# A change to a kernel

A Trainium2 kernel in Tile for eight cores. Each change is traced through the code before it is run; then its result is given, and at the end why.

## The inputs

From the reference program:

~~~python
D_MODEL = 1024
BATCH = 1
SEQ = 2048
DEPTH = 1
SSM_WIDTH = 512
SSM_GROUP = 16
SSM_GROUPS = SSM_WIDTH // SSM_GROUP
SSM_STATE = 64
ATT_HEADS = 8
ATT_HEAD_DIM = 64
ATT_WIDTH = ATT_HEADS * ATT_HEAD_DIM
KV_LATENT = 128
IDX_HEADS = 4
IDX_HEAD_DIM = 64
TOPK_MAX = 256
Q_BLOCK = 128
FFN_HIDDEN = ((-(-8 * D_MODEL // 3) + 255) // 256) * 256
IN_SIZES = (SSM_WIDTH, ATT_WIDTH, KV_LATENT, IDX_HEADS * IDX_HEAD_DIM, IDX_HEAD_DIM, IDX_HEADS, D_MODEL, D_MODEL)
D_IN = sum(IN_SIZES)
EPS = 1e-6
kernel_name = "hybrid_s5_dsa_swiglu_adaln"
~~~

The reference program's inputs, by name, type and shape, before any split over the cores:

~~~text
x: bfloat16 [1, 2048, 1024]
c: bfloat16 [1, 1024]
w_mod: bfloat16 [1, 1024, 6144]
b_mod: bfloat16 [1, 6144]
norm1_g: bfloat16 [1, 1024]
w_in: bfloat16 [1, 1024, 3524]
ssm_a_re: bfloat16 [1, 32, 64]
ssm_a_im: bfloat16 [1, 32, 64]
ssm_log_dt: bfloat16 [1, 32]
ssm_b_re: bfloat16 [1, 32, 64, 16]
ssm_b_im: bfloat16 [1, 32, 64, 16]
ssm_c_re: bfloat16 [1, 32, 16, 64]
ssm_c_im: bfloat16 [1, 32, 16, 64]
ssm_d: bfloat16 [1, 512]
w_ssm_glu: bfloat16 [1, 512, 2048]
b_ssm_glu: bfloat16 [1, 2048]
kv_norm_g: bfloat16 [1, 128]
idx_k_norm_g: bfloat16 [1, 64]
w_uk: bfloat16 [1, 128, 8, 64]
w_uv: bfloat16 [1, 128, 8, 64]
w_attn_proj: bfloat16 [1, 512, 1024]
w_out: bfloat16 [1, 1024, 1024]
norm2_g: bfloat16 [1, 1024]
w_ffn_gate: bfloat16 [1, 1024, 2816]
w_ffn_up: bfloat16 [1, 1024, 2816]
w_ffn_down: bfloat16 [1, 2816, 1024]
final_g: bfloat16 [1024]
~~~

## The kernel

This version passes the check below. Parts that the changes do not touch are left out, as marked.

~~~python
import math
import numpy as np
import concourse.bass as bass
from concourse import mybir
F32 = mybir.dt.float32
BF16 = mybir.dt.bfloat16
F16 = mybir.dt.float16
ACT = mybir.ActivationFunctionType
OP = mybir.AluOpType
AX = mybir.AxisListType
CORES = ("core_a", "core_b", "hbm")
GROUPS = [list(range(8))]
EPS = 1e-6
NEG = -1.0e30
MAGIC = 12582912.0
TWO_PI = 2.0 * math.pi
D, HID, TOPK = 1024, 2816, 256
C_XS, C_Q, C_IX, C_GA = 0, 512, 1024, 1476
N_IX = 452
SPAN = 2.0 ** 13
DELTA = SPAN * 2.0 ** -31
QS = 256.0
NEG_S = -3.0 * SPAN
NIT = 18
RING = 6
def input_shard_spec():
    return {
        "w_mod": (None, None, CORES),
        "b_mod": (None, CORES),
    }
def kernel(tc, ins, outs):
    nc = tc.nc
    out = outs[0]
    vec, act, pool, pe, sp = nc.vector, nc.scalar, nc.gpsimd, nc.tensor, nc.sync
    import contextlib
    st = contextlib.ExitStack()
    with st:
        cst = st.enter_context(tc.sbuf_pool(name="cst", bufs=1))
        sml = st.enter_context(tc.sbuf_pool(name="sml", bufs=2))
        wk = st.enter_context(tc.sbuf_pool(name="wk", bufs=2))
        big = st.enter_context(tc.sbuf_pool(name="big", bufs=1))
        ring = st.enter_context(tc.sbuf_pool(name="ring", bufs=1))
        phase = contextlib.ExitStack()
        st.enter_context(phase)
        def newpool(name):
            phase.close()
            return phase.enter_context(tc.sbuf_pool(name=name, bufs=1, reuse_waits="tile"))
        er = newpool("er")
        ps = st.enter_context(tc.psum_pool(name="ps", bufs=4))
        pl = st.enter_context(tc.psum_pool(name="pl", bufs=2))
        def T(shape, dt, name, p=cst, **kw):
            return p.tile(list(shape), dt, name=name, **kw)
        def mmps(name="mm"):
            return ps.tile([128, 512], F32, name=name, tag="mm")
        def allgather(dst, src, stream=None):
            with tc.collective(replica_groups=GROUPS, shared_outs=[dst], sems=1, stream=stream) as cc:
                (r,) = cc.sems
                n = len(src.shape) - 1
                f = " ".join("abcd"[:n])
                inc = cc.remote_dma_broadcast_einops(dst, src, remote_sem=r, repeat=f"R p {f} -> S p R {f}")
                cc.wait_inc(r, inc, acquire=[dst])
        def alltoall(dst, src, stream=None):
            with tc.collective(replica_groups=GROUPS, shared_outs=[dst], sems=1, stream=stream) as cc:
                (r,) = cc.sems
                inc = cc.remote_dma_broadcast_einops(
                    dst, src, remote_sem=r, rearrange="R (S c) f -> S (R c) f", sizes={"S": 8, "R": 8})
                cc.wait_inc(r, inc, acquire=[dst])
        ET = mybir.EngineType
        start = contextlib.ExitStack()
        start.enter_context(tc.manual_schedule(engines={ET.PE, ET.Activation, ET.DVE, ET.Pool, ET.SP}))
        crw = T([8, 128], BF16, "crw")
        sp.dma_start(crw[:], ins["c"][0].rearrange("(k p) -> k p", p=128))
        wmod = T([128, 8, 768], BF16, "wmod", er, tag="w0")
        wmv = ins["w_mod"][0].rearrange("(k p) n -> p k n", p=128)
        sp.dma_start(wmod[:, 0:4], wmv[:, 0:4])
        act.dma_start(wmod[:, 4:8], wmv[:, 4:8])
        pid = sp.partition_id()
        x_sb = T([128, 2, D], BF16, "x_sb", big)
        xv = ins["x"][0].rearrange("(t j l) d -> l j t d", l=8, j=128)
        sp.dma_start(x_sb[:], xv[bass.ds(pid, 1)].rearrange("o j t d -> (o j) t d"))
        lvals = nc.inline_tensor(np.repeat(np.arange(8, dtype=np.float32)[:, None], 128, 1).reshape(8, 128, 1))
        lval = T([128, 1], F32, "lval")
        sp.dma_start(lval[:], lvals[bass.ds(pid, 1)].rearrange("o p f -> (o p) f"))
        def wview(name, c0=None, c1=None):
            v = ins[name][0]
            if c0 is not None:
                v = v[:, c0:c1]
            return v.rearrange("(k p) n -> p k n", p=128)
        wix = T([128, 8, N_IX], BF16, "wix", er)
        sp.dma_start(wix[:], wview("w_in", C_IX, C_IX + N_IX))
        idf = T([128, 128], F32, "idf")
        pool.memset(idf[:], 0.0)
        pool.affine_select(out=idf[:], in_=idf[:], compare_op=OP.not_equal, fill=1.0, base=0,
                           pattern=[[-1, 128]], channel_multiplier=1)
        mhalf = T([128, 8], F32, "mhalf")
        pool.memset(mhalf[:], -0.5)
        rows = T([46, 128], BF16, "rows")
        pool.dma_start(rows[24:30, :], ins["b_mod"][0].rearrange("(k p) -> k p", p=128))
        pool.dma_start(rows[8:16, :], ins["norm1_g"][0].rearrange("(k p) -> k p", p=128))
        pool.dma_start(rows[16:24, :], ins["norm2_g"][0].rearrange("(k p) -> k p", p=128))
        pool.dma_start(rows[30:46, :], ins["b_ssm_glu"][0].rearrange("(k p) -> k p", p=128))
        pool.dma_start(rows[0:8, :], ins["final_g"].rearrange("(k p) -> k p", p=128))
        def bcast(ap_1d, n, name):
            t = T([128, n], BF16, name)
            pool.dma_start(t[:], ap_1d.unsqueeze(0).broadcast_to([128, n]))
            return t
# ... lines 107 to 111 left out
        vec.memset(ones_f[:], 1.0)
        idh = T([128, 128], F16, "idh")
        vec.tensor_copy(idh[:], idf[:])
        ones_b = T([128, 128], BF16, "ones_b")
        vec.memset(ones_b[:], 1.0)
        ones_h = T([128, 128], F16, "ones_h")
        vec.memset(ones_h[:], 1.0)
        def rsqrt_pool(dst, src, w):
            pool.tensor_tensor(out=dst, in0=src, in1=mhalf[:, 0:w], op=OP.pow)
        tp = ps.tile([128, 512], BF16, name="tp", tag="mm")
        pe.transpose(tp[:, 0:8], crw[:, :], idb[0:8, 0:8])
        condf = T([128, 8], F32, "condf")
        act.activation(condf[:], tp[:, 0:8], ACT.Silu)
        cond2 = T([128, 8, 2], BF16, "cond2")
        vec.tensor_copy(cond2[:, :, 0], condf[:])
        vec.tensor_tensor(out=cond2[:, :, 1], in0=condf[:], in1=cond2[:, :, 0], op=OP.subtract)
        pms = []
        for kh in range(2):
            pm = pl.tile([128, 1024], F32, name="pm", tag="pb")
            for i in range(6):
                for k in range(4 * kh, 4 * kh + 4):
                    pe.matmul(pm[:, 2 * i:2 * i + 2], lhsT=wmod[:, k, 128 * i:128 * i + 128], rhs=cond2[:, k, :],
                              start=(k % 4 == 0), stop=(k % 4 == 3))
            pms.append(pm[:, 0:12].rearrange("p (i t) -> p i t", t=2))
        tp2 = ps.tile([128, 512], BF16, name="tp2", tag="mm")
        pe.transpose(tp2[:, 0:46], rows[:, :], idb[0:46, 0:46])
# ... lines 138 to 143 left out
        vec.tensor_tensor(out=m6[:, 1], in0=m6[:, 0], in1=pms[1], op=OP.add)
        vec.tensor_tensor(out=mod6[:], in0=m6[:, 1, :, 0], in1=pvec[:, 24:30], op=OP.add)
        vec.tensor_tensor(out=mod6[:], in0=mod6[:], in1=m6[:, 1, :, 1], op=OP.add)
        mod = T([128, 8, 6], F32, "mod")
        allgather(mod[:], mod6[:])
        ssv = T([128, 2], F32, "ssv")
        sq = [T([128, D], BF16, f"sq{t}", er) for t in range(2)]
        act.activation(sq[0][:], x_sb[:, 0, :], ACT.Square, accum_out=ssv[:, 0:1])
        act.activation(sq[1][:], x_sb[:, 1, :], ACT.Square, accum_out=ssv[:, 1:2])
        vec.tensor_scalar(ssv[:], ssv[:], 1.0 / D, EPS, op0=OP.mult, op1=OP.add)
        rs1 = T([128, 2], F32, "rs1")
        rsqrt_pool(rs1[:], ssv[:], 2)
        xn = T([128, 2, D], F32, "xn", er)
        for t in range(2):
            vec.tensor_scalar(xn[:, t, :], x_sb[:, t, :], rs1[:, t:t + 1], None, op0=OP.mult)
        ddB = T([128, 8, 256], F32, "ddB", er)
        pool.iota(ddB[:], pattern=[[1, 8], [8, 256]], base=-1024, channel_multiplier=-8,
                  allow_small_or_imprecise_dtypes=True)
        def wtile(name, shape, view, after=None):
            t = T(shape, BF16, name, ring, tag="w", bufs=RING)
            if after is not None:
                vec.tensor_copy(t[:, 0, 0:1], after)
            sp.dma_start(t[:], view)
            return t
        wxs = wtile("wxs", [128, 8, 512], wview("w_in", C_XS, C_XS + 512), rs1[:, 0:1])
        wq = wtile("wq", [128, 8, 512], wview("w_in", C_Q, C_Q + 512), rs1[:, 0:1])
        wuk = T([128, 512], BF16, "wuk", er)
        sp.dma_start(wuk[:], ins["w_uk"][0].rearrange("c h d -> c (h d)"))
        wuv = T([128, 512], BF16, "wuv", big)
        sp.dma_start(wuv[:], ins["w_uv"][0].rearrange("c h d -> c (h d)"))
        pidg = pool.partition_id()
        def mine(name, pat):
            v = ins[name][0].rearrange("(g s) " + pat + " -> s g " + pat, s=8)
            return v[bass.ds(pidg, 1)].rearrange("o g " + pat + " -> (o g) " + pat)
        rws = T([12, 128], BF16, "rws")
        crow = T([64, 2, 2, 64], BF16, "crow")
# ... lines 180 to 185 left out
        pool.dma_start(rws[4:8, :].rearrange("g (h p) -> g h p", h=2), dim_)
        dv = ins["ssm_d"][0].rearrange("(g s c) -> s g c", s=8, c=16)[bass.ds(pidg, 1)].rearrange("o g c -> (o g) c")
        pool.dma_start(rws[8:12, :].rearrange("g (l c) -> g l c", l=8), dv.unsqueeze(1).broadcast_to([4, 8, 16]))
        ldv = ins["ssm_log_dt"][0].rearrange("(g s) -> s g", s=8)[bass.ds(pidg, 1)]
        pool.dma_start(ldt[:], ldv.broadcast_to([128, 4]))
        for h in range(2):
            for bt, nm in ((br, "ssm_b_re"), (bi, "ssm_b_im")):
                pool.dma_start(bt[64 * h:64 * h + 64], mine(nm, "p c").rearrange("g p c -> p g c"))
        for i, nm in enumerate(("ssm_c_re", "ssm_c_im")):
            for g in range(4):
                pool.dma_start(crow[16 * g:16 * g + 16, i, 0, :], mine(nm, "c p")[g])
# ... lines 197 to 200 left out
        vec.scalar_tensor_tensor(out=a1[:], in0=scale1, scalar=1.0, in1=pvec[:, 8:16], op0=OP.add, op1=OP.mult)
        gkm = T([128, 1], F32, "gkm")
        vec.tensor_reduce(out=gkm[:], in_=gk[:], axis=AX.X, op=OP.max, apply_absolute_value=True)
        uh = T([128, 8, 256], BF16, "uh", big)
        ul = T([128, 8, 256], BF16, "ul", er)
        pts_ = [pl.tile([128, 1024], F32, name="pix", tag="pb") for _ in range(2)]
        trs = {}
        def xtrans(k):
            tx = mmps("tx")
            for k2 in range(2):
                for t in range(2):
                    pe.transpose(tx[:, 256 * k2 + 128 * t:256 * k2 + 128 * t + 128], xn[:, t, 128 * (k + k2):128 * (k + k2) + 128], idf[:])
                trs[k + k2] = tx[:, 256 * k2:256 * k2 + 256]
        def proj(k):
            for t in range(2):
                for i, u in enumerate((uh, ul)):
                    pe.matmul(pts_[t][:, 0:N_IX], lhsT=u[:, k, 128 * t:128 * t + 128], rhs=wix[:, k, :],
                              start=(k == 0 and i == 0), stop=(k == 7 and i == 1))
# ... lines 219 to 235 left out
        for t in range(2):
# ... lines 237 to 239 left out
            vec.scalar_tensor_tensor(out=kn[:], in0=pt[:, 384:448], scalar=r2_[:, t, 1:2], in1=gk[:], op0=OP.mult, op1=OP.mult)
            kc = T([128, 128], F16, f"kc{t}", sml)
            vec.tensor_copy(kc[:, 0:64], kn[:])
            vec.tensor_tensor(out=kc[:, 64:128], in0=kn[:], in1=kc[:, 0:64], op=OP.subtract)
            th = ps.tile([128, 1024], F16, name="th", tag="mm")
            pe.transpose(th[:, 0:128], kvs[:, 512 + 128 * t:640 + 128 * t], idh[:])
            pe.transpose(th[:, 128:256], kc[:], idh[:])
            act.copy(kvs[:].rearrange("p (a t q) -> p a t q", a=3, t=2)[:, 0:2, t, :],
                     th[:, 0:256].rearrange("p (a q) -> p a q", a=2))
        kv = T([128, 8, 768], F16, "kv", big)
        allgather(kv[:], kvs[:])
        cT = kv[:, :, 0:256]
        KT = kv[:, :, 256:512]
        cN = kv[:, :, 512:768].rearrange("p r (t c) -> p r t c", t=2)
        start.close()
        tc.no_sync_barrier()
        qhT = T([128, 4, 256], F16, "qhT", big)
        qlT = T([128, 4, 256], F16, "qlT", big)
        wrow = T([128, 2, 4], F32, "wrow")
        L0 = T([128, 2], F32, "L0")
        for t in range(2):
            sb = T([128, 260], F32, "ixsb", er, bufs=2)
            act.copy(sb[:, 0:256], pts_[t][:, 128:384])
            act.copy(sb[:, 256:260], pts_[t][:, 448:452])
            sq2 = T([128, 256], F32, "sq2", er)
            act.activation(sq2[:], sb[:, 0:256], ACT.Square)
            s6 = T([128, 4], F32, "s6", sml)
# ... lines 267 to 271 left out
            vec.scalar_tensor_tensor(out=qn[:], in0=sb[:, 0:256].rearrange("p (h d) -> p h d", d=64), scalar=QS,
                                     in1=r6[:].unsqueeze(2).broadcast_to([128, 4, 64]), op0=OP.mult, op1=OP.mult)
            qh = T([128, 4, 2, 64], F16, "qh", sml)
            vec.tensor_copy(qh[:, :, 0, :], qn[:])
            vec.tensor_copy(qh[:, :, 1, :], qh[:, :, 0, :])
            qlo = T([128, 4, 2, 64], F16, "qlo", sml)
            vec.tensor_tensor(out=qlo[:, :, 0, :], in0=qn[:], in1=qh[:, :, 0, :], op=OP.subtract)
            vec.tensor_copy(qlo[:, :, 1, :], qlo[:, :, 0, :])
            wa = T([128, 4], F32, "wa", sml)
            vec.tensor_tensor(out=wa[:], in0=s6[:], in1=r6[:], op=OP.mult)
            vec.tensor_tensor(out=wa[:], in0=wa[:], in1=sb[:, 256:260], op=OP.mult)
            wsum = T([128, 1], F32, "wsum", sml)
            vec.tensor_reduce(out=wsum[:], in_=wa[:], axis=AX.X, op=OP.add, apply_absolute_value=True)
            vec.tensor_scalar(wsum[:], wsum[:], gkm[:, 0:1], 8.5, op0=OP.mult, op1=OP.mult)
            vec.tensor_scalar(wsum[:], wsum[:], 1e-30, None, op0=OP.add)
            vec.reciprocal(wsum[:], wsum[:])
            vec.tensor_scalar(wrow[:, t, :], wa[:], wsum[:, 0:1], SPAN / QS, op0=OP.mult, op1=OP.mult)
            wn = T([128, 4], F32, "wn", sml)
            vec.tensor_scalar(wn[:], wrow[:, t, :], 0.0, None, op0=OP.min)
            lo = T([128, 1], F32, "lo", sml)
            vec.tensor_reduce(out=lo[:], in_=wn[:], axis=AX.X, op=OP.add)
            vec.tensor_scalar(lo[:], lo[:], gkm[:, 0:1], 8.02 * QS, op0=OP.mult, op1=OP.mult)
            vec.tensor_scalar(L0[:, t:t + 1], lo[:], -(2.0 ** -10) * SPAN, None, op0=OP.add)
            th = ps.tile([128, 1024], F16, name="thq", tag="mm")
            for h in range(4):
                pe.transpose(th[:, 128 * h:128 * h + 128], qh[:, h].rearrange("p a b -> p (a b)"), idh[:])
                pe.transpose(th[:, 512 + 128 * h:640 + 128 * h], qlo[:, h].rearrange("p a b -> p (a b)"), idh[:])
            vec.tensor_copy(qhT[:, :, 128 * t:128 * t + 128], th[:, 0:512].rearrange("p (h q) -> p h q", h=4))
            act.copy(qlT[:, :, 128 * t:128 * t + 128], th[:, 512:1024].rearrange("p (h q) -> p h q", h=4))
        wg = [wtile(f"wg{i}", [128, 8, 512], wview("w_in", C_GA + 512 * i, C_GA + 512 * (i + 1)), qlT[:, 0, 0:1]) for i in range(4)]
        wglu = [wtile(f"wglu{i}", [128, 2, 2048], wview("w_ssm_glu")[:, 2 * i:2 * i + 2, :]) for i in range(2)]
        wgv, wuv_ = wview("w_ffn_gate"), wview("w_ffn_up")
        wdv = ins["w_ffn_down"][0].rearrange("(k p) n -> p k n", p=128)
        accA = T([128, 8, 128], F32, "accA", big)
        accB = T([128, 8, 256], F32, "accB", big, tag="accB")
        lvA = T([128, 1], F32, "lvA")
        vec.tensor_scalar(lvA[:], lval[:], -1024.0, None, op0=OP.add)
        ddd = T([128, 8, 128], F32, "ddd", er)
        for acc, n, lv, off in ((accA, 128, lvA, 1024.0), (accB, 256, lval, 0.0)):
            vec.tensor_scalar(acc[:], ddB[:, :, 0:n], lv[:, 0:1], NEG_S, op0=OP.is_gt, op1=OP.mult)
            dst = ddd if n == 128 else ddB
            vec.tensor_scalar(dst[:], ddB[:, :, 0:n], off, -DELTA, op0=OP.add, op1=OP.mult)
            vec.tensor_tensor(out=acc[:], in0=acc[:], in1=dst[:], op=OP.add)
        ptab = nc.inline_tensor(np.repeat((2.0 ** -np.arange(NIT + 1, dtype=np.float32))[None], 128, 0))
        pw2 = T([128, NIT + 1], F32, "pw2")
        sp.dma_start(pw2[:], ptab[:, :])
        idx9 = T([128, 9], F32, "idx9")
        pool.iota(idx9[:], pattern=[[1, 9]], base=0, channel_multiplier=0, allow_small_or_imprecise_dtypes=True)
        a2 = T([128, 8], F32, "a2")
        vec.scalar_tensor_tensor(out=a2[:], in0=scale2, scalar=1.0, in1=pvec[:, 16:24], op0=OP.add, op1=OP.mult)
        xst = T([128, 4, 256], BF16, "xst", er)
        for gp in range(2):
            px = mmps("px")
            for g2 in range(2):
                g = 2 * gp + g2
                for k in range(8):
                    pe.matmul(px[:, 256 * g2:256 * g2 + 256], lhsT=wxs[:, k, 128 * g:128 * g + 128], rhs=uh[:, k, :], start=(k == 0), stop=(k == 7))
            act.copy(xst[:, 2 * gp:2 * gp + 2, :].rearrange("p a b -> p (a b)"), px[:])
        X = T([128, 4, 256], BF16, "X", big)
        alltoall(X[:].rearrange("p g j -> p (g j)"), xst[:].rearrange("p g j -> p (g j)"))
        wukT = T([128, 4, 128], BF16, "wukT", er)
        tw = ps.tile([128, 512], BF16, name="tw", tag="mm")
        for hp in range(4):
            pe.transpose(tw[:, 128 * hp:128 * hp + 128], wuk[:, 128 * hp:128 * hp + 128], idb[:])
        vec.tensor_copy(wukT[:].rearrange("p a b -> p (a b)"), tw[:])
        qT = T([128, 4, 256], F16, "qT", er)
        for gp in range(2):
            pq = mmps("pq")
            for g2 in range(2):
                hp = 2 * gp + g2
                for k in range(8):
                    pe.matmul(pq[:, 256 * g2:256 * g2 + 256], lhsT=wq[:, k, 128 * hp:128 * hp + 128], rhs=uh[:, k, :],
                              start=(k == 0), stop=(k == 7))
            act.copy(qT[:, 2 * gp:2 * gp + 2, :].rearrange("p a b -> p (a b)"), pq[:])
        qlat = T([128, 8, 256], F16, "qlat", big)
        qlv = qlat[:].rearrange("p (a b) j -> p a b j", b=2)
        for h2 in range(2):
            for hh in range(2):
                pa = mmps("pqa")
                for i in range(2):
                    hp = 2 * hh + i
                    pe.matmul(pa[:, 256 * i:256 * i + 256], lhsT=wukT[64 * h2:64 * h2 + 64, hp, :],
                              rhs=qT[64 * h2:64 * h2 + 64, hp, :], start=True, stop=True)
                act.mul(qlv[:, 2 * hh:2 * hh + 2, h2, :], pa[:].rearrange("p (a j) -> p a j", a=2), 0.125)
        md = newpool("md")
        def pt_(name, shape=(128, 4)):
            return T(list(shape), F32, name, md)
        def ptt(o, a, b, op):
            pool.tensor_tensor(out=o, in0=a, in1=b, op=op)
        def pts(o, a, s1, s2, o1, o2=None):
            if o2 is None:
                pool.tensor_scalar(o, a, s1, None, op0=o1)
            else:
                pool.tensor_scalar(o, a, s1, s2, op0=o1, op1=o2)
        svt = ps.tile([128, 512], BF16, name="svt", tag="mm")
# ... lines 367 to 369 left out
        are, aim = svec[:, 0:4], svec[:, 4:8]
        dtv = pt_("dtv")
        act.activation(dtv[:], ldt[:], ACT.Exp)
        ar = pt_("ar")
        ptt(ar[:], are, dtv[:], OP.mult)
        tau = pt_("tau")
        ptt(tau[:], aim, dtv[:], OP.mult)
        pts(tau[:], tau[:], 1.0 / TWO_PI, None, OP.mult)
        rnd = pt_("rnd")
        pts(rnd[:], tau[:], MAGIC, MAGIC, OP.add, OP.subtract)
        ptt(tau[:], tau[:], rnd[:], OP.subtract)
        t8 = pt_("t8")
        pts(t8[:], tau[:], 8.0, None, OP.mult)
        pts(rnd[:], t8[:], MAGIC, MAGIC, OP.add, OP.subtract)
        ptt(t8[:], t8[:], rnd[:], OP.subtract)
        nio = pt_("nio", (128, 256))
        pool.iota(nio[:], pattern=[[1, 256]], base=0, channel_multiplier=0, allow_small_or_imprecise_dtypes=True)
        lng = T([128, 2, 4, 256], F32, "lng", md)
        lnr = T([128, 2, 4, 256], F32, "lnr", md, tag="y")
        for g in range(4):
            vec.tensor_scalar(lng[:, 1, g, :], nio[:], t8[:, g:g + 1], None, op0=OP.mult)
        vec.tensor_scalar(lng[:, 0], lng[:, 1], 0.25, None, op0=OP.add)
        vec.tensor_scalar(lnr[:], lng[:], MAGIC, MAGIC, op0=OP.add, op1=OP.subtract)
        vec.tensor_tensor(out=lng[:], in0=lng[:], in1=lnr[:], op=OP.subtract)
        cst_t = lng
        act.activation(cst_t[:], lng[:], ACT.Sin, scale=TWO_PI)
        CTt, STt = cst_t[:, 0], cst_t[:, 1]
        tc.no_sync_barrier()
        tiles = ((accA, 128, 1024), (accB, 256, 2048))
        for t, (acc, n, tot) in enumerate(tiles):
            rs_ = 512 // n
            for r0 in range(0, 8, rs_):
                for h in range(4):
                    pi = mmps("pi")
                    kr = KT[:, r0:r0 + rs_, 0:n]
                    pe.matmul(pi[:], lhsT=qhT[:, h, 128 * t:128 * t + 128], rhs=kr, start=True, stop=False)
                    pe.matmul(pi[:], lhsT=qlT[:, h, 128 * t:128 * t + 128], rhs=kr, start=False, stop=True)
                    rl = T([128, 512], F32, "rl", md, tag="rl", bufs=3)
                    act.activation(rl[:], pi[:], ACT.Relu)
                    av = acc[:, r0:r0 + rs_, :].rearrange("p r j -> p (r j)")
                    vec.scalar_tensor_tensor(out=av, in0=rl[:], scalar=wrow[:, t, h:h + 1], in1=av, op0=OP.mult, op1=OP.add)
        tc.no_sync_barrier()
        phi = pt_("phi", (128, 2))
        pool.memset(phi[:], 0.0)
        pool.memset(phi[64:128, 0:1], -0.25)
        pool.memset(phi[64:128, 1:2], 0.25)
        NP = 9
        ang = pt_("ang", (128, 4, 4, NP))
        nir = pt_("nir", (128, NP))
        pool.iota(nir[:], pattern=[[-1, NP]], base=7, channel_multiplier=0, allow_small_or_imprecise_dtypes=True)
        pool.memset(nir[:, 8:9], 0.0)
        mg = pt_("mg", (128, 2, 4, NP))
        for g in range(4):
            pts(ang[:, 0, g, :], nir[:], tau[:, g:g + 1], phi[:, 0:1], OP.mult, OP.add)
            pts(ang[:, 2, g, :], nio[:, 0:NP], tau[:, g:g + 1], phi[:, 1:2], OP.mult, OP.add)
            pts(mg[:, 0, g, :], nir[:], ar[:, g:g + 1], None, OP.mult)
            pts(mg[:, 1, g, :], nio[:, 0:NP], ar[:, g:g + 1], None, OP.mult)
        for kd in (0, 2):
            pool.tensor_copy(ang[:, kd + 1], ang[:, kd])
            pts(ang[:, kd], ang[:, kd], 0.25, None, OP.add)
        angf = ang[:].rearrange("p a g n -> p (a g n)")
        rnd2 = pt_("rnd2", (128, 16 * NP))
        pts(rnd2[:], angf, MAGIC, MAGIC, OP.add, OP.subtract)
        ptt(angf, angf, rnd2[:], OP.subtract)
        act.activation(mg[:], mg[:], ACT.Exp)
        trg = pt_("trg", (128, 4, 4, NP))
        act.activation(trg[:].rearrange("p a g n -> p (a g n)"), angf, ACT.Sin, scale=TWO_PI)
        for hf in range(2):
            ptt(trg[:, 2 * hf:2 * hf + 2], trg[:, 2 * hf:2 * hf + 2], mg[:, hf].unsqueeze(1).broadcast_to([128, 2, 4, NP]), OP.mult)
        lb = pt_("lb", (128, 2, 4))
        lba = pt_("lba", (128, 2, 4))
# ... lines 441 to 466 left out
        ptt(cim[:], cim[:], den[:], OP.mult)
        def bc16(a):
            return a.unsqueeze(2).broadcast_to([128, 4, 16])
        bbr = pt_("bbr", (128, 4, 16))
# ... lines 471 to 476 left out
        ptt(tb[:], br[:], bc16(cim[:]), OP.mult)
        ptt(bbi[:], bbi[:], tb[:], OP.add)
        pool.tensor_copy(crow[:, :, 1, :], crow[:, :, 0, :])
        crt = pt_("crt", (128, 2, 4, 16))
        for i in range(2):
            tcp = ps.tile([128, 512], BF16, name="tcp", tag="mm")
            pe.transpose(tcp[:, 0:64], crow[:, i].rearrange("p a b -> p (a b)"), idb[0:64, 0:64])
            act.copy(crt[:, i].rearrange("p g c -> p (g c)"), tcp[:, 0:64])
        WET = T([128, 4, 8, 16], BF16, "WET", md)
        WSWT = T([128, 4, 8, 16], BF16, "WSWT", md)
        WY = T([128, 4, 9, 16], BF16, "WY", md)
        WY2 = T([128, 4, 9, 16], BF16, "WY2", md)
        def pair(dst, n, terms, op, neg=False):
            os_ = []
            for q, (kd, coef) in enumerate(terms):
                o = T([128, 4, 9, 16], F32, f"pr{q}", md, tag=f"pr{q}")
                ptt(o[:, :, 0:n, :], coef.unsqueeze(2).broadcast_to([128, 4, n, 16]),
                    trg[:, kd, :, 0:n].unsqueeze(3).broadcast_to([128, 4, n, 16]), OP.mult)
                os_.append(o[:, :, 0:n, :])
            if neg:
                ptt(os_[0], os_[0], os_[1], op)
                pts(dst[:], os_[0], -1.0, None, OP.mult)
            else:
                ptt(dst[:], os_[0], os_[1], op)
        pair(WET, 8, ((0, bbr[:]), (1, bbi[:])), OP.subtract)
        pair(WSWT, 8, ((1, bbr[:]), (0, bbi[:])), OP.add)
        pair(WY, 9, ((2, crt[:, 0]), (3, crt[:, 1])), OP.subtract)
        pair(WY2, 9, ((3, crt[:, 0]), (2, crt[:, 1])), OP.add, neg=True)
        WE = T([128, 4, 128], BF16, "WE", md)
        WSW = T([128, 4, 128], BF16, "WSW", md)
        for src, dst in ((WET, WE), (WSWT, WSW)):
            tt_ = ps.tile([128, 512], BF16, name="tt_", tag="mm")
            for g in range(4):
                pe.transpose(tt_[:, 128 * g:128 * g + 128], src[:, g].rearrange("p l c -> p (l c)"), idb[:])
            act.copy(dst[:].rearrange("p g m -> p (g m)"), tt_[:])
        fpad = T([128, 4, 240], BF16, "fpad", md)
        ypad = T([128, 4, 256], BF16, "ypad", md)
        pool.memset(fpad[:], 0.0)
        pool.memset(ypad[:], 0.0)
        pool.tensor_copy(fpad[:, :, 112:128], WET[:, :, 7, :])
        pool.tensor_copy(ypad[:, :, 128:256], WY[:, :, 0:8, :].rearrange("p g l c -> p g (l c)"))
        WT = T([128, 4, 128], BF16, "WT", md)
        ptz = mmps("ptz")
        for g in range(4):
            for l in range(8):
                pe.matmul(ptz[:, 128 * g:128 * g + 128], lhsT=fpad[:, g, 112 - 16 * l:240 - 16 * l],
                          rhs=ypad[:, g, 128 - 16 * l:256 - 16 * l], start=(l == 0), stop=(l == 7))
        for g in range(4):
            vec.scalar_tensor_tensor(out=WT[:, g, :], in0=idf[:], scalar=svec[:, 8 + g:9 + g],
                                     in1=ptz[:, 128 * g:128 * g + 128], op0=OP.mult, op1=OP.add)
        accs = [a[:].rearrange("p r j -> p (r j)") for a in (accA, accB)]
        jkA = T([128, 1024], BF16, "jkA", md, tag="rl", bufs=3)
        jkB = T([128, 2048], BF16, "jkB", md)
        def tiny(name, w=1):
            return T([128, w], F32, name, sml, tag=name, bufs=2)
        def countB(thr, name):
            c = tiny(name)
            vec.tensor_scalar(jkB[:], accs[1], thr, None, op0=OP.is_ge, op1=OP.add, accum_out=c[:])
            return c
        def countA(neg_thr, name):
            c = tiny(name)
            act.activation(jkA[:], accs[0], ACT.Sign, bias=neg_thr, accum_out=c[:])
            return c
# ... lines 540 to 594 left out
        loA = tiny("loA")
        pool.tensor_tensor(out=loA[:], in0=sgh[:], in1=state[0][0][:], op=OP.subtract)
        state[0][0] = loA
        mbA = T([128, 1024], BF16, "mbA", big)
        mbB = T([128, 2048], BF16, "mbB", big)
        mbs = (mbA, mbB)
        for t in range(2):
            tot = 1024 * (t + 1)
            lo, wt = state[t]
            hi = tiny(f"hi{t}")
            vec.tensor_tensor(out=hi[:], in0=lo[:], in1=wt[:, NIT - 1:NIT], op=OP.add)
            low = tiny(f"low{t}")
            vec.tensor_tensor(out=low[:], in0=lo[:], in1=wt[:, NIT:NIT + 1], op=OP.subtract)
            y = T([128, 2048], F32, "y", md, tag="y")
            c = tiny(f"ch{t}")
            vec.tensor_scalar(y[:, 0:tot], accs[t], hi[:, 0:1], None, op0=OP.is_ge, op1=OP.add, accum_out=c[:])
            vec.scalar_tensor_tensor(out=y[:, 0:tot], in0=y[:, 0:tot], scalar=NEG, in1=accs[t], op0=OP.mult, op1=OP.add)
            v9 = tiny(f"v9{t}", 9)
            vec.memset(v9[:, 8:9], NEG)
            vec.max(out=v9[:, 0:8], in_=y[:, 0:tot])
            rk = tiny(f"rk{t}")
            vec.tensor_scalar(rk[:], c[:], -1.0, TOPK - 1.0, op0=OP.mult, op1=OP.add)
            vec.tensor_scalar(rk[:], rk[:], 8.0, None, op0=OP.min)
            oh = tiny(f"oh{t}", 9)
            vec.scalar_tensor_tensor(out=oh[:], in0=idx9[:], scalar=rk[:, 0:1], in1=v9[:], op0=OP.is_equal, op1=OP.mult)
            thr = tiny(f"thr{t}")
            vec.tensor_reduce(out=thr[:], in_=oh[:], axis=AX.X, op=OP.add)
            vec.tensor_tensor(out=thr[:], in0=thr[:], in1=low[:], op=OP.max)
            vec.tensor_scalar(mbs[t][:], accs[t], thr[:, 0:1], NEG, op0=OP.is_lt, op1=OP.mult)
        wap = wtile("wap", [128, 4, 1024], wview("w_attn_proj"))
        wo = [wtile(f"wo{i}", [128, 4, 1024], wview("w_out")[:, 4 * i:4 * i + 4, :]) for i in range(2)]
        sga = T([128, 8, 256], BF16, "sga", md)
        sgb = T([128, 8, 256], BF16, "sgb", big)
        for i in range(4):
            dst = (sga, sgb)[i // 2]
            for fp in range(2):
                pg = mmps("pg")
                for f2 in range(2):
                    for k in range(8):
                        c0 = 128 * (2 * fp + f2)
                        pe.matmul(pg[:, 256 * f2:256 * f2 + 256], lhsT=wg[i][:, k, c0:c0 + 128], rhs=uh[:, k, :],
                                  start=(k == 0), stop=(k == 7))
                f0 = 4 * (i % 2) + 2 * fp
                act.activation(dst[:, f0:f0 + 2, :].rearrange("p a b -> p (a b)"), pg[:], ACT.Sigmoid)
        gbc = T([128, 3, D], BF16, "gbc", big)
        m24 = T([128, 24], BF16, "m24")
        for i, g_ in enumerate((gate1, gate2, fg)):
            vec.tensor_copy(m24[:, 8 * i:8 * i + 8], g_)
        tpm = ps.tile([128, 512], BF16, name="tpm", tag="mm")
# ... lines 644 to 646 left out
        for i in range(3):
            for q in range(2):
                pb_ = mmps("pbc")
                for k in range(4):
                    pe.matmul(pb_[:, 128 * k:128 * k + 128], lhsT=idb[0:24, 8 * i + 4 * q + k:8 * i + 4 * q + k + 1].broadcast_to([24, 128]), rhs=mrow[:], start=True, stop=True)
                act.copy(gbc[:, i, 512 * q:512 * q + 512], pb_[:])
        Ep = T([128, 4, 256], F32, "Ep", md)
        Zs = T([128, 4, 256], F32, "Zs", md)
        zc = T([128, 4, 256], BF16, "zc", md, tag="zc")
# ... lines 656 to 659 left out
        for gp in range(2):
# ... lines 661 to 675 left out
        vec.tensor_tensor(out=zc[:, :, 1:256], in0=Zs[:, :, 1:256], in1=CTt[:, :, 0:255], op=OP.mult)
        vec.tensor_tensor(out=zsn[:, :, 1:256], in0=Zs[:, :, 1:256], in1=STt[:, :, 0:255], op=OP.mult)
        gy = T([128, 4, 256], BF16, "gy", md, tag="zsn")
        for gp in range(2):
            py = mmps("py")
# ... lines 681 to 687 left out
        GY = T([128, 4, 256], BF16, "GY", md, tag="zc")
# ... lines 689 to 701 left out
        at = newpool("at")
        attT = T([128, 4, 256], BF16, "attT", big)
        for t in range(2):
# ... lines 705 to 709 left out
            for hg in range(2):
                PT = T([128, 16, 4, 128], F16, "PT", at, tag="PT", bufs=2)
                Z = T([128, 4], F32, "Z", sml)
                for h4 in range(4):
# ... lines 714 to 716 left out
                    for hf in range(nh):
                        pb = pl.tile([128, 1024], F32, name="pb", tag="pb")
# ... lines 719 to 727 left out
                    P = T([128, 2048], F16, "P", at, tag="P", bufs=2)
                    act.activation(P[:, 0:tot], ng[:, 0:tot], ACT.Exp, scale=-1.0, bias=m0, accum_out=Z[:, h4:h4 + 1])
                    for k8 in range(nkt // 8):
                        tr = ps.tile([128, 8, 128], F16, name="tr", tag="mm")
# ... lines 732 to 762 left out
        u2 = T([128, 8, 256], BF16, "u2", lt)
        def row_rstd(t, name):
            sqh = T([128, D], BF16, "sqh", lt, tag="sqh")
            v = T([128, 1], F32, name + "v", sml, tag=f"{name}v{t}")
            act.activation(sqh[:], h[:, t, :], ACT.Square, scale=D ** -0.5, accum_out=v[:])
            vec.tensor_scalar(v[:], v[:], EPS, None, op0=OP.add)
            r = T([128, 1], F32, name, sml, tag=f"{name}r{t}")
            rsqrt_pool(r[:], v[:], 1)
            return r
        for t in range(2):
# ... lines 773 to 783 left out
            tu = ps.tile([128, 1024], BF16, name="tu", tag="mm")
# ... lines 785 to 810 left out
        for t in range(2):
            pd = pl.tile([128, 1024], F32, name="pd", tag="pb")
# ... lines 813 to 828 left out
~~~

## The check

Each version is built for the chip and then run in the instruction-level simulator with its race detector on. The run must end, and the outputs must be finite and agree with the reference within bounds. A version can fail by a data race, a semaphore race, a deadlock, NaN or inf, wrong values, a read of memory that it has not written, or a refusal by the build. The simulator fills memory that was never written with NaN and refuses most reads of bytes that still belong to an earlier tile. Tile gives a tile its slot at its first write; tiles of one tag take their slots in the order in which the code first writes them, while other ready work may be reordered; a deadlock over slots is found when the kernel is built. The race detector takes semaphore waits and drains, with what follows from them, as order. Queue order serves between TensorE's matmuls and transposes, except in the row-tile case below; on another engine it does not order a compute instruction's write after an earlier compute instruction's read, whatever the distance. It also counts as data races, when nothing orders them, two engines on one PSUM bank and 32-partition quadrant, reads included; two matmuls from different row tiles of one tiling mode into one bank and quadrant; and two Pool instructions in which different Q7 cores both read or both write the same 16 partitions, the cores being counted from each operand's start partition. A wait on an engine's compute instruction covers its earlier compute instructions. Most reads of SBUF or PSUM bytes last written under another tensor's name are refused, padding included.

## Change 1, to the kernel above

~~~diff
--- before.py
+++ after.py
@@ -21,7 +21,7 @@
 DELTA = SPAN * 2.0 ** -31
 QS = 256.0
 NEG_S = -3.0 * SPAN
-NIT = 18
+NIT = 17
 RING = 6
 def input_shard_spec():
     return {
@@ -70,17 +70,17 @@
         start.enter_context(tc.manual_schedule(engines={ET.PE, ET.Activation, ET.DVE, ET.Pool, ET.SP}))
         crw = T([8, 128], BF16, "crw")
         sp.dma_start(crw[:], ins["c"][0].rearrange("(k p) -> k p", p=128))
+        pid = sp.partition_id()
+        lvals = nc.inline_tensor(np.repeat(np.arange(8, dtype=np.float32)[:, None], 128, 1).reshape(8, 128, 1))
+        lval = T([128, 1], F32, "lval")
+        sp.dma_start(lval[:], lvals[bass.ds(pid, 1)].rearrange("o p f -> (o p) f"))
         wmod = T([128, 8, 768], BF16, "wmod", er, tag="w0")
         wmv = ins["w_mod"][0].rearrange("(k p) n -> p k n", p=128)
         sp.dma_start(wmod[:, 0:4], wmv[:, 0:4])
         act.dma_start(wmod[:, 4:8], wmv[:, 4:8])
-        pid = sp.partition_id()
         x_sb = T([128, 2, D], BF16, "x_sb", big)
         xv = ins["x"][0].rearrange("(t j l) d -> l j t d", l=8, j=128)
         sp.dma_start(x_sb[:], xv[bass.ds(pid, 1)].rearrange("o j t d -> (o j) t d"))
-        lvals = nc.inline_tensor(np.repeat(np.arange(8, dtype=np.float32)[:, None], 128, 1).reshape(8, 128, 1))
-        lval = T([128, 1], F32, "lval")
-        sp.dma_start(lval[:], lvals[bass.ds(pid, 1)].rearrange("o p f -> (o p) f"))
         def wview(name, c0=None, c1=None):
             v = ins[name][0]
             if c0 is not None:
@@ -94,6 +94,9 @@
                            pattern=[[-1, 128]], channel_multiplier=1)
         mhalf = T([128, 8], F32, "mhalf")
         pool.memset(mhalf[:], -0.5)
+        ddB = T([128, 8, 256], F32, "ddB", er)
+        pool.iota(ddB[:], pattern=[[1, 8], [8, 256]], base=-1024, channel_multiplier=-8,
+                  allow_small_or_imprecise_dtypes=True)
         rows = T([46, 128], BF16, "rows")
         pool.dma_start(rows[24:30, :], ins["b_mod"][0].rearrange("(k p) -> k p", p=128))
         pool.dma_start(rows[8:16, :], ins["norm1_g"][0].rearrange("(k p) -> k p", p=128))
@@ -125,6 +128,16 @@
         cond2 = T([128, 8, 2], BF16, "cond2")
         vec.tensor_copy(cond2[:, :, 0], condf[:])
         vec.tensor_tensor(out=cond2[:, :, 1], in0=condf[:], in1=cond2[:, :, 0], op=OP.subtract)
+        accA = T([128, 8, 128], F32, "accA", big)
+        accB = T([128, 8, 256], F32, "accB", big, tag="accB")
+        lvA = T([128, 1], F32, "lvA")
+        vec.tensor_scalar(lvA[:], lval[:], -1024.0, None, op0=OP.add)
+        ddd = T([128, 8, 128], F32, "ddd", er)
+        for acc, n, lv, off in ((accA, 128, lvA, 1024.0), (accB, 256, lval, 0.0)):
+            vec.tensor_scalar(acc[:], ddB[:, :, 0:n], lv[:, 0:1], NEG_S, op0=OP.is_gt, op1=OP.mult)
+            dst = ddd if n == 128 else ddB
+            vec.tensor_scalar(dst[:], ddB[:, :, 0:n], off, -DELTA, op0=OP.add, op1=OP.mult)
+            vec.tensor_tensor(out=acc[:], in0=acc[:], in1=dst[:], op=OP.add)
         pms = []
         for kh in range(2):
             pm = pl.tile([128, 1024], F32, name="pm", tag="pb")
@@ -156,9 +169,6 @@
         xn = T([128, 2, D], F32, "xn", er)
         for t in range(2):
             vec.tensor_scalar(xn[:, t, :], x_sb[:, t, :], rs1[:, t:t + 1], None, op0=OP.mult)
-        ddB = T([128, 8, 256], F32, "ddB", er)
-        pool.iota(ddB[:], pattern=[[1, 8], [8, 256]], base=-1024, channel_multiplier=-8,
-                  allow_small_or_imprecise_dtypes=True)
         def wtile(name, shape, view, after=None):
             t = T(shape, BF16, name, ring, tag="w", bufs=RING)
             if after is not None:
@@ -167,7 +177,7 @@
             return t
         wxs = wtile("wxs", [128, 8, 512], wview("w_in", C_XS, C_XS + 512), rs1[:, 0:1])
         wq = wtile("wq", [128, 8, 512], wview("w_in", C_Q, C_Q + 512), rs1[:, 0:1])
-        wuk = T([128, 512], BF16, "wuk", er)
+        wuk = T([128, 512], BF16, "wuk", big)
         sp.dma_start(wuk[:], ins["w_uk"][0].rearrange("c h d -> c (h d)"))
         wuv = T([128, 512], BF16, "wuv", big)
         sp.dma_start(wuv[:], ins["w_uv"][0].rearrange("c h d -> c (h d)"))
@@ -253,6 +263,14 @@
         cN = kv[:, :, 512:768].rearrange("p r (t c) -> p r t c", t=2)
         start.close()
         tc.no_sync_barrier()
+        xst = T([128, 4, 256], BF16, "xst", big)
+        def xs_proj(gp):
+            px = mmps("px")
+            for g2 in range(2):
+                g = 2 * gp + g2
+                for k in range(8):
+                    pe.matmul(px[:, 256 * g2:256 * g2 + 256], lhsT=wxs[:, k, 128 * g:128 * g + 128], rhs=uh[:, k, :], start=(k == 0), stop=(k == 7))
+            act.copy(xst[:, 2 * gp:2 * gp + 2, :].rearrange("p a b -> p (a b)"), px[:])
         qhT = T([128, 4, 256], F16, "qhT", big)
         qlT = T([128, 4, 256], F16, "qlT", big)
         wrow = T([128, 2, 4], F32, "wrow")
@@ -292,6 +310,7 @@
             vec.tensor_reduce(out=lo[:], in_=wn[:], axis=AX.X, op=OP.add)
             vec.tensor_scalar(lo[:], lo[:], gkm[:, 0:1], 8.02 * QS, op0=OP.mult, op1=OP.mult)
             vec.tensor_scalar(L0[:, t:t + 1], lo[:], -(2.0 ** -10) * SPAN, None, op0=OP.add)
+            xs_proj(t)
             th = ps.tile([128, 1024], F16, name="thq", tag="mm")
             for h in range(4):
                 pe.transpose(th[:, 128 * h:128 * h + 128], qh[:, h].rearrange("p a b -> p (a b)"), idh[:])
@@ -299,19 +318,8 @@
             vec.tensor_copy(qhT[:, :, 128 * t:128 * t + 128], th[:, 0:512].rearrange("p (h q) -> p h q", h=4))
             act.copy(qlT[:, :, 128 * t:128 * t + 128], th[:, 512:1024].rearrange("p (h q) -> p h q", h=4))
         wg = [wtile(f"wg{i}", [128, 8, 512], wview("w_in", C_GA + 512 * i, C_GA + 512 * (i + 1)), qlT[:, 0, 0:1]) for i in range(4)]
-        wglu = [wtile(f"wglu{i}", [128, 2, 2048], wview("w_ssm_glu")[:, 2 * i:2 * i + 2, :]) for i in range(2)]
         wgv, wuv_ = wview("w_ffn_gate"), wview("w_ffn_up")
         wdv = ins["w_ffn_down"][0].rearrange("(k p) n -> p k n", p=128)
-        accA = T([128, 8, 128], F32, "accA", big)
-        accB = T([128, 8, 256], F32, "accB", big, tag="accB")
-        lvA = T([128, 1], F32, "lvA")
-        vec.tensor_scalar(lvA[:], lval[:], -1024.0, None, op0=OP.add)
-        ddd = T([128, 8, 128], F32, "ddd", er)
-        for acc, n, lv, off in ((accA, 128, lvA, 1024.0), (accB, 256, lval, 0.0)):
-            vec.tensor_scalar(acc[:], ddB[:, :, 0:n], lv[:, 0:1], NEG_S, op0=OP.is_gt, op1=OP.mult)
-            dst = ddd if n == 128 else ddB
-            vec.tensor_scalar(dst[:], ddB[:, :, 0:n], off, -DELTA, op0=OP.add, op1=OP.mult)
-            vec.tensor_tensor(out=acc[:], in0=acc[:], in1=dst[:], op=OP.add)
         ptab = nc.inline_tensor(np.repeat((2.0 ** -np.arange(NIT + 1, dtype=np.float32))[None], 128, 0))
         pw2 = T([128, NIT + 1], F32, "pw2")
         sp.dma_start(pw2[:], ptab[:, :])
@@ -319,22 +327,29 @@
         pool.iota(idx9[:], pattern=[[1, 9]], base=0, channel_multiplier=0, allow_small_or_imprecise_dtypes=True)
         a2 = T([128, 8], F32, "a2")
         vec.scalar_tensor_tensor(out=a2[:], in0=scale2, scalar=1.0, in1=pvec[:, 16:24], op0=OP.add, op1=OP.mult)
-        xst = T([128, 4, 256], BF16, "xst", er)
-        for gp in range(2):
-            px = mmps("px")
-            for g2 in range(2):
-                g = 2 * gp + g2
-                for k in range(8):
-                    pe.matmul(px[:, 256 * g2:256 * g2 + 256], lhsT=wxs[:, k, 128 * g:128 * g + 128], rhs=uh[:, k, :], start=(k == 0), stop=(k == 7))
-            act.copy(xst[:, 2 * gp:2 * gp + 2, :].rearrange("p a b -> p (a b)"), px[:])
         X = T([128, 4, 256], BF16, "X", big)
         alltoall(X[:].rearrange("p g j -> p (g j)"), xst[:].rearrange("p g j -> p (g j)"))
-        wukT = T([128, 4, 128], BF16, "wukT", er)
+        md = newpool("md")
+        tiles = ((accA, 128, 1024), (accB, 256, 2048))
+        for t, (acc, n, tot) in enumerate(tiles):
+            rs_ = 512 // n
+            for r0 in range(0, 8, rs_):
+                for h in range(4):
+                    pi = mmps("pi")
+                    kr = KT[:, r0:r0 + rs_, 0:n]
+                    pe.matmul(pi[:], lhsT=qhT[:, h, 128 * t:128 * t + 128], rhs=kr, start=True, stop=False)
+                    pe.matmul(pi[:], lhsT=qlT[:, h, 128 * t:128 * t + 128], rhs=kr, start=False, stop=True)
+                    rl = T([128, 512], F32, "rl", md, tag="rl", bufs=3)
+                    act.activation(rl[:], pi[:], ACT.Relu)
+                    av = acc[:, r0:r0 + rs_, :].rearrange("p r j -> p (r j)")
+                    vec.scalar_tensor_tensor(out=av, in0=rl[:], scalar=wrow[:, t, h:h + 1], in1=av, op0=OP.mult, op1=OP.add)
+        tc.no_sync_barrier()
+        wukT = T([128, 4, 128], BF16, "wukT", md, tag="wsw")
         tw = ps.tile([128, 512], BF16, name="tw", tag="mm")
         for hp in range(4):
             pe.transpose(tw[:, 128 * hp:128 * hp + 128], wuk[:, 128 * hp:128 * hp + 128], idb[:])
         vec.tensor_copy(wukT[:].rearrange("p a b -> p (a b)"), tw[:])
-        qT = T([128, 4, 256], F16, "qT", er)
+        qT = T([128, 4, 256], F16, "qT", md, tag="zc")
         for gp in range(2):
             pq = mmps("pq")
             for g2 in range(2):
@@ -353,7 +368,6 @@
                     pe.matmul(pa[:, 256 * i:256 * i + 256], lhsT=wukT[64 * h2:64 * h2 + 64, hp, :],
                               rhs=qT[64 * h2:64 * h2 + 64, hp, :], start=True, stop=True)
                 act.mul(qlv[:, 2 * hh:2 * hh + 2, h2, :], pa[:].rearrange("p (a j) -> p a j", a=2), 0.125)
-        md = newpool("md")
         def pt_(name, shape=(128, 4)):
             return T(list(shape), F32, name, md)
         def ptt(o, a, b, op):
@@ -387,28 +401,13 @@
         lng = T([128, 2, 4, 256], F32, "lng", md)
         lnr = T([128, 2, 4, 256], F32, "lnr", md, tag="y")
         for g in range(4):
-            vec.tensor_scalar(lng[:, 1, g, :], nio[:], t8[:, g:g + 1], None, op0=OP.mult)
-        vec.tensor_scalar(lng[:, 0], lng[:, 1], 0.25, None, op0=OP.add)
-        vec.tensor_scalar(lnr[:], lng[:], MAGIC, MAGIC, op0=OP.add, op1=OP.subtract)
-        vec.tensor_tensor(out=lng[:], in0=lng[:], in1=lnr[:], op=OP.subtract)
+            pts(lng[:, 1, g, :], nio[:], t8[:, g:g + 1], None, OP.mult)
+        pts(lng[:, 0], lng[:, 1], 0.25, None, OP.add)
+        pts(lnr[:], lng[:], MAGIC, MAGIC, OP.add, OP.subtract)
+        ptt(lng[:], lng[:], lnr[:], OP.subtract)
         cst_t = lng
         act.activation(cst_t[:], lng[:], ACT.Sin, scale=TWO_PI)
         CTt, STt = cst_t[:, 0], cst_t[:, 1]
-        tc.no_sync_barrier()
-        tiles = ((accA, 128, 1024), (accB, 256, 2048))
-        for t, (acc, n, tot) in enumerate(tiles):
-            rs_ = 512 // n
-            for r0 in range(0, 8, rs_):
-                for h in range(4):
-                    pi = mmps("pi")
-                    kr = KT[:, r0:r0 + rs_, 0:n]
-                    pe.matmul(pi[:], lhsT=qhT[:, h, 128 * t:128 * t + 128], rhs=kr, start=True, stop=False)
-                    pe.matmul(pi[:], lhsT=qlT[:, h, 128 * t:128 * t + 128], rhs=kr, start=False, stop=True)
-                    rl = T([128, 512], F32, "rl", md, tag="rl", bufs=3)
-                    act.activation(rl[:], pi[:], ACT.Relu)
-                    av = acc[:, r0:r0 + rs_, :].rearrange("p r j -> p (r j)")
-                    vec.scalar_tensor_tensor(out=av, in0=rl[:], scalar=wrow[:, t, h:h + 1], in1=av, op0=OP.mult, op1=OP.add)
-        tc.no_sync_barrier()
         phi = pt_("phi", (128, 2))
         pool.memset(phi[:], 0.0)
         pool.memset(phi[64:128, 0:1], -0.25)
@@ -503,7 +502,7 @@
         pair(WY, 9, ((2, crt[:, 0]), (3, crt[:, 1])), OP.subtract)
         pair(WY2, 9, ((3, crt[:, 0]), (2, crt[:, 1])), OP.add, neg=True)
         WE = T([128, 4, 128], BF16, "WE", md)
-        WSW = T([128, 4, 128], BF16, "WSW", md)
+        WSW = T([128, 4, 128], BF16, "WSW", md, tag="wsw")
         for src, dst in ((WET, WE), (WSWT, WSW)):
             tt_ = ps.tile([128, 512], BF16, name="tt_", tag="mm")
             for g in range(4):
@@ -621,6 +620,7 @@
             vec.tensor_reduce(out=thr[:], in_=oh[:], axis=AX.X, op=OP.add)
             vec.tensor_tensor(out=thr[:], in0=thr[:], in1=low[:], op=OP.max)
             vec.tensor_scalar(mbs[t][:], accs[t], thr[:, 0:1], NEG, op0=OP.is_lt, op1=OP.mult)
+        wglu = [wtile(f"wglu{i}", [128, 2, 2048], wview("w_ssm_glu")[:, 2 * i:2 * i + 2, :]) for i in range(2)]
         wap = wtile("wap", [128, 4, 1024], wview("w_attn_proj"))
         wo = [wtile(f"wo{i}", [128, 4, 1024], wview("w_out")[:, 4 * i:4 * i + 4, :]) for i in range(2)]
         sga = T([128, 8, 256], BF16, "sga", md)
~~~

### Trace

1. The diff, hunk by hunk.
   - `NIT` goes from 18 to 17. It sizes `pw2` and the index into `wt`.
   - `pid`, `lvals` and the `lval` DMA move ahead of `wmod` on SP.
   - The `ddB` iota moves ahead of the `rows` DMAs on Pool.
   - `accA`, `accB`, `lvA`, `ddd` and the mask loop move into the manual section, after `cond2`.
   - `wuk` goes from `er` to `big` (1 KiB).
   - `xst` goes from `er` to `big` (2 KiB). Its matmuls become `xs_proj(t)` inside the index-query loop.
   - `wglu` moves from after `wg` to just before `wap`.
   - `newpool("md")` and the scoring loop move ahead of `wukT`, with one barrier after the loop.
   - `wukT` goes to `md` under tag `wsw`, shared with `WSW`. `qT` goes to `md` under tag `zc`, shared with `zc` and `GY`.
   - Five statements for `lng`/`lnr` move from DVE to Pool.

2. `NIT`. `pw2` has 18 columns, 2^0 to 2^-17, and `ptab` follows the same constant. The printed readers are `wt[:, NIT - 1:NIT]` (column 16) and `wt[:, NIT:NIT + 1]` (column 17), both in range if `wt` is NIT+1 wide. The search loop and `wt` are left out. Does a coarser bracket break selection? The tail takes values under `hi`, extracts eight with `vec.max`, and picks rank 255 minus the count above `hi`. It fails only when more than eight values lie between the wanted one and `hi`. If the width at column 0 is about SPAN = 8192, column 17 is 0.0625 and `hi` lies 0.125 above `lo`. The bound behind `wsum` takes 64 per normalised dot product (8.5 times `gkm` leaves slack), where a typical one is near 8, so the scores spread over hundreds of units. With 2048 columns the local density is about one per unit, and 0.125 units holds well under one value. Eight extracted values leave ample room. Rows with fewer than 256 legal keys keep `lo` near `L0`, and the masked entries sit near -24576, far lower. No wrong selection follows.

3. `lval` and `pid`. `pid = sp.partition_id()` still precedes `bass.ds(pid, 1)` in both the `lval` and the `x_sb` loads. `lval` is written once, by DMA, and first read by `vec.tensor_scalar(lvA[:], lval[:], -1024.0, ...)`, later in the text. The data dependency gives DVE its wait.

4. The masks inside the manual section, where each engine keeps program order. Can a cycle of queues arise? DVE waits on the `lval` DMA, which is second on SP after `crw`, and on the iota, which follows only `idf` and `mhalf` work on Pool. No printed instruction ahead of either waits on DVE, so both arrive. The later DVE reads of `pms` are only delayed, and PE waits for `cond2`, which precedes the masks.
   Trip 1: `accA` from `ddB[:, :, 0:128]` and `lvA`; `ddd` = (`ddB` + 1024) times -DELTA; add. Trip 2: `accB` from the full `ddB` and `lval`; `ddB` overwritten in place; add. `accA` has already read `ddB` by then. Order and operands match the old block. The Trainium skill warns that DVE's drain does not make a same-engine read-after-write safe; these are tracked tile accesses, so the framework inserts the waits. Every two-input DVE operation here starts at partition 0, so the quadrant hang does not apply.

5. The phase pool. Does anything read an `er` tile after `newpool("md")`? The `er` names printed are `wmod`, `wix`, `sq0/1`, `xn`, `ddB`, `ul`, `ixsb`, `sq2`, `ddd` and formerly `wuk`, `xst`, `wukT`, `qT`. `wuk` is still read after the close, by the `tw` transposes, and is now in `big`. `xst` feeds the `alltoall` and is in `big`. `wukT` and `qT` are created in `md`. `ddB` and `ddd` have their last printed read in the mask block. Pools of tiles on left-out lines cannot be seen. `md` tiles over old `er` bytes carry `reuse_waits="tile"`.

6. `xs_proj(t)`. t=0 makes `px` for groups 0 and 1; t=1 for groups 2 and 3, so `xst` is full before `alltoall`. `px` is 512 fp32, one bank, with two successive groups in columns 0-255 and 256-511; the first is finished before the second sets `first_mm`, so cleared bits lose nothing. Tag `mm` has four slots, and first writes run `px`, `thq`, `px`, `thq`, `pi`... Each `px` and `thq` is emptied by `act.copy` or `vec.tensor_copy` needing no later slot. `qhT`, `qlT` and `wrow` are complete before scoring. No cycle.

7. Ring, six slots. First-write order: `wxs`, `wq`, `wg0..3` fill 0-5; then `wglu0`, `wglu1`, `wap`, `wo0`, `wo1`. The order is the old one. `wglu0` takes the slot of `wxs`, last read in `xs_proj(1)`; `wglu1` that of `wq`, last read for `qT`. `wap` then waits for `wg0`, read by the `pg` loop, which needs no later ring tile. The use of `wglu` is not printed; the name and the `gy`/`GY` code place it after the new definition, and nothing printed between the two positions reads it.

8. Scoring. `rl` uses three slots in `md`: 4 heads × 2 groups of four ranks for `accA`, then 4 × 4 for `accB`, 24 tiles in all. Each is written by ACT and read once by DVE. `KT` comes from the `kv` gather, acquired earlier. `jkA` takes tag `rl` afterwards. `tiles` was already defined ahead of its users and stays so.

9. Shared tags. `wukT` is [128,4,128] BF16, 1 KiB, as is `WSW`; its last readers are the `pqa` matmuls, long before `WSW`'s copy, and neither depends on `WSW`. `qT` is 2 KiB like `zc`; the same matmuls release it. Could `zc` read stale `qT` bytes? The printed write covers `[:, :, 1:256]`; column 0's writer must be among the left-out lines, and the slot change does not remove it. `WSW` and `wukT` are written whole.

10. `lng` on Pool. Operands are SBUF tiles (`nio`, `t8`, `lng`, `lnr`), so Pool's lack of PSUM access is not touched. The per-partition scalar form and the MAGIC pair already appear on Pool for `ang` and `rnd`. MAGIC needs fp32 rounding between the two operations; `rnd` depends on the same. |t8·n| is at most about 128, well inside the range. `lng` and `lnr` start at partition 0 in all five instructions, so one Q7 core serves the same 16 partitions throughout. `act.activation(cst_t...)` waits through the tile. The following `phi` memsets, one starting at partition 64, touch other bytes and keep their own tracked dependencies.

11. Space. `big` gains 3 KiB, `er` loses 6 KiB, `md` gains nothing because both new tiles share existing tags. The total cannot be formed with the left-out tiles. The printed `md` (about 62 KiB), `big` (around 70) and ring (48) leave room under about 208 KiB.

12. Weighing. No fault was met. The riskiest new access is `wuk` read after the phase pool closes, settled by `wuk = T([128, 512], BF16, "wuk", big)`; next is the 17-step bracket, settled by the eight-value extraction. The remaining uncertainty is the unseen search loop and the exact space total. The forecast is a pass.

Verdict before the run: it passes the check (chance of passing: 80 in 100).

### Result

The version passed the check.

## Why change 1 passed

A near version deadlocked:

~~~text
concourse.bass_interp.DeadlockException: Deadlock detected!
Tile wglu1_563 (needed by I-564, InstDMACopy from kernel.py::176) is waiting for a slot of tag 'w' of pool 'ring' (bufs=6); all of that tag's slots are held by wg0_549, wg1_552, wg2_555, wg3_558, wglu0_561, wq_261.
If the tiles on a line above must be live at the same time, raise bufs= for their tag or give some of them another tag.
Core 0, ins I-725, InstTileBarrier from kernel.py::347 deadlocked waiting for instruction I-564, InstDMACopy from kernel.py::176 to start in instruction I-725
[cut]
~~~

From that version to this one:

~~~diff
--- before.py
+++ after.py
@@ -319,5 +319,4 @@
             act.copy(qlT[:, :, 128 * t:128 * t + 128], th[:, 512:1024].rearrange("p (h q) -> p h q", h=4))
         wg = [wtile(f"wg{i}", [128, 8, 512], wview("w_in", C_GA + 512 * i, C_GA + 512 * (i + 1)), qlT[:, 0, 0:1]) for i in range(4)]
-        wglu = [wtile(f"wglu{i}", [128, 2, 2048], wview("w_ssm_glu")[:, 2 * i:2 * i + 2, :]) for i in range(2)]
         wgv, wuv_ = wview("w_ffn_gate"), wview("w_ffn_up")
         wdv = ins["w_ffn_down"][0].rearrange("(k p) n -> p k n", p=128)
@@ -622,4 +621,5 @@
             vec.tensor_tensor(out=thr[:], in0=thr[:], in1=low[:], op=OP.max)
             vec.tensor_scalar(mbs[t][:], accs[t], thr[:, 0:1], NEG, op0=OP.is_lt, op1=OP.mult)
+        wglu = [wtile(f"wglu{i}", [128, 2, 2048], wview("w_ssm_glu")[:, 2 * i:2 * i + 2, :]) for i in range(2)]
         wap = wtile("wap", [128, 4, 1024], wview("w_attn_proj"))
         wo = [wtile(f"wo{i}", [128, 4, 1024], wview("w_out")[:, 4 * i:4 * i + 4, :]) for i in range(2)]
~~~

The change puts scoring and its closing `tc.no_sync_barrier()` ahead of the `qT` projection, the last printed reader of `wq`. The ring has `RING = 6` slots of tag `w`: `wxs`, `wq` and `wg0` to `wg3` fill them, so `wglu0` takes the slot of `wxs`, free after `xs_proj(1)`, and `wglu1` must wait for one of `wq` and `wg0` to `wg3` to be released.

The near version kept `wglu` directly after `wg`, before that barrier. Its message fits: `wglu1_563` waits for a slot held by `wg0_549`, `wg1_552`, `wg2_555`, `wg3_558`, `wglu0_561` and `wq_261`, and `InstTileBarrier` I-725 waits for I-564 to start. The message places the barrier at `kernel.py::347`. By the hunk headers of change 1, the `tc.no_sync_barrier()` that closes scoring is line 346 of this version, and the early `wglu` line makes it 347 in the near version. I-564 needs one of these tiles released, but the `pq` matmuls that read `wq`, the `pg` matmuls that read `wg0` to `wg3` and the reads of `wglu0` all come after that barrier. That closes a cycle.

The rule, from the message, is that the barrier waits for an earlier-written DMA to start, and that DMA needs its slot. In this version `wglu = [...]` stands after `mbs[t][:]` and before `wap`, so both loads follow the `wq` reads and the barrier. The original kernel could keep `wglu` early because its `pq` matmuls stood before both scoring barriers.

The trace in hindsight. Step 7 decided it: it matched `wglu1` with the slot of `wq`, last read for `qT`. It never set that reader against the scoring barrier, so the reason for the move was missed.

False words:
- Step 2, "more than eight values": with eight values between the wanted one and `hi`, `rk` is already 8 and picks the `NEG` column of `v9`.
- Step 2, "takes 64 per normalised dot product": the printed bounds take 8.5 times `gkm` for `wsum` and 8.02 times `gkm` (times `QS`) for `L0`.
- Step 1, "Five statements": four changed statements, making seven instructions (four in the loop plus three).
- Step 10, "all five instructions": seven. "one starting at partition 64": two `phi` memsets do.
- Step 11, `big` "around 70": the printed tiles sum to 64 KiB.

Step 2 guessed score spread and key density with the search loop left out; step 9's column 0 of `zc` and step 11's total also rested on left-out lines. The pass settles `NIT = 17` for the test's inputs, the space and these reads in the simulator; nothing about a chip.

To carry over. When a barrier moves ahead of the last reader of a tile in a fixed-size tag, check every tile load written before that barrier: if the slots it could take are freed only by readers after the barrier, the build deadlocks.
